# A change to a kernel

A Trainium2 kernel in raw Bass. Each change is traced through the code before it is run; then its result is given, and at the end why.

## The inputs

From the reference program:

~~~python
D_MODEL = 1024
BATCH = 1
SEQ = 512
DEPTH = 2
DEC_BATCH = 8
DEC_SEQ = 1
PAST_LEN = 2048
PAGE_SIZE = 128
N_A_LAYERS = DEPTH // 2
N_B_LAYERS = DEPTH - N_A_LAYERS
GLA_HEADS = 4
GLA_DK = D_MODEL // 2 // GLA_HEADS
GLA_DV = D_MODEL // GLA_HEADS
GLA_GATE_RANK = 16
GLA_GATE_NORM = 16.0
GLA_CHUNK = 64
MLA_HEADS = 8
MLA_Q_RANK = 3 * D_MODEL // 8
MLA_KV_RANK = D_MODEL // 4
MLA_NOPE = 64
MLA_ROPE = 32
MLA_QK = MLA_NOPE + MLA_ROPE
MLA_V = 64
ROPE_THETA = 10000.0
Q_BLOCK = 128
MOE_GROUPS = 4
MOE_EXP_PER_GROUP = 4
MOE_EXPERTS = MOE_GROUPS * MOE_EXP_PER_GROUP
MOE_TOP_K = 2
MOE_D_FF = D_MODEL // 4
NORM_EPS = 1e-6
kernel_name = 'yoco_gla_mla_hmoe_step'
F32 = jnp.float32
~~~

The reference program's inputs, by name, type and shape:

~~~text
x_prompt: float32 [1, 512, 1024]
x_sample: float32 [8, 1, 1024]
c_prompt: float32 [1, 1024]
c_sample: float32 [8, 1024]
state_gla: float32 [1, 8, 4, 128, 256]
cache_ckv: float32 [160, 128, 256]
cache_krope: float32 [160, 128, 32]
page_table: int32 [8, 16]
ada_w: float32 [2, 1024, 6144]
ada_b: float32 [2, 6144]
mix_norm: float32 [2, 1024]
ffn_norm: float32 [2, 1024]
gla_w_in: float32 [1, 1024, 3088]
gla_w_gate_up: float32 [1, 16, 512]
gla_b_gate: float32 [1, 512]
gla_out_norm: float32 [1, 256]
gla_w_out: float32 [1, 1024, 1024]
mla_w_dq: float32 [1, 1024, 384]
mla_q_lat_norm: float32 [1, 384]
mla_w_uq: float32 [1, 384, 768]
mla_q_norm: float32 [1, 96]
mla_w_out: float32 [1, 512, 1024]
kv_in_norm: float32 [1024]
kv_w_dkv: float32 [1024, 288]
kv_lat_norm: float32 [256]
kv_w_uk: float32 [256, 8, 64]
kv_w_uv: float32 [256, 8, 64]
kv_k_norm: float32 [96]
moe_w_group: float32 [2, 1024, 4]
moe_b_group: float32 [2, 4]
moe_w_router: float32 [2, 1024, 16]
moe_b_router: float32 [2, 16]
moe_w_gate: float32 [2, 16, 1024, 256]
moe_w_up: float32 [2, 16, 1024, 256]
moe_w_down: float32 [2, 16, 256, 1024]
~~~

## The kernel

This version passes the check below. Parts that the changes do not touch are left out, as marked.

~~~python
from contextlib import ExitStack, contextmanager
import numpy as np
import concourse.bass as bass
from concourse import mybir
F32 = mybir.dt.float32
I32 = mybir.dt.int32
U32 = mybir.dt.uint32
ALU = mybir.AluOpType
ACT = mybir.ActivationFunctionType
AX = mybir.AxisListType
P = 128
D = 1024
KD = D // P
NP, NS = 512, 8
T = NP + NS
HT = T // 2
QT = NP // P
EPS = 1e-6
GH, DK, DV, GR = 4, 128, 256, 16
C = 64
NC = NP // C
MH, NOPE, ROPE, MV = 8, 64, 32, 64
QK = NOPE + ROPE
QR, KVR = 384, 256
PAST, PAGE = 2048, 128
NPG = PAST // PAGE
PSL = 8
PROW = KVR + ROPE
NE, NG, NEG, FF = 16, 4, 4, 256
BIG = 1.0e30
# ... lines 31 to 33 left out
SLOTS = 4
# ... lines 35 to 39 left out
MIXN, FFNN, ADAB, GBIAS, ONORM, KVIN, QLAT, KVLAT, QNN, QNR, KNN, KNR = 0, 16, 32, 128, 132, 134, 142, 145, 147, 148, 149, 150
NVEC = 151
# ... lines 42 to 81 left out
FIRST = {}
_n = 0
for _s, _k in STAGES:
    FIRST[_s] = _n
    _n += _k
RING = {f"ada{j}": (j % SLOTS, j // SLOTS + 1) for j in range(24)}
# ... lines 88 to 97 left out
LAST_USE = {"ada20": 21, "ada21": 22, "ada22": 23, "ada23": 24}
# ... lines 99 to 101 left out
    LAST_USE[_name] = FIRST[_stage] + _k
# ... lines 103 to 109 left out
class Order:
# ... lines 111 to 116 left out
    def __call__(self, ins, sem=None, hold=True):
        sem = sem or self.own
        self.c[sem.name] = self.c.get(sem.name, 0) + 1
        ins.then_inc(sem, 1)
        if sem not in self.open:
# ... lines 122 to 124 left out
    def settle(self):
        for sem in self.open:
            self.eng.wait_ge(sem, self.value(sem))
        self.open = []
    @contextmanager
    def loop(self, trips, per):
        per = {s.name: k for s, k in per}
        start = dict(self.c)
        with self.eng.Fori(0, trips) as i:
            self.i, self.per = i, per
            yield i
            self.settle()
        self.i = None
        for name in set(self.c) | set(per):
            got = self.c.get(name, 0) - start.get(name, 0)
            assert got == per.get(name, 0), (name, got, per)
            self.c[name] = start.get(name, 0) + trips * got
def trunk_program(nc, io):
    with ExitStack() as ctx:
        def sb(name, shape, dt=F32):
            return ctx.enter_context(nc.sbuf_tensor(name, shape, dt))
        def sem(name):
            return ctx.enter_context(nc.semaphore(name))
        PS = ctx.enter_context(nc.psum_tensor("PS", [P, 8, 512], F32))
        CONST = sb("CONST", [P, NCONST])
        VEC = sb("VEC", [P, NVEC])
        WRT = sb("WRT", [P, 2, KD, NG + NE])
        BRT = sb("BRT", [P, 2, NG + NE])
        PTB = sb("PTB", [1, NS * NPG], I32)
        EPST = sb("EPST", [P, 1])
        CT = sb("CT", [P, KD, 1 + NS])
        IDX = sb("IDX", [P, NCH, NE], U32)
        HOLD = sb("HOLD", [1, 2])
        IDXO = sb("IDXO", [P, 1], U32)
        FLAG = sb("FLAG", [1, 1], I32)
        MOD = sb("MOD", [P, 2 * 6 * KD, 1 + NS])
        AM = sb("AM", [P, KD, 1 + NS])
        TS = sb("TS", [P, 2 * NS])
        RS = sb("RS", [P, 2, T])
        X = sb("X", [P, KD, T])
        H = sb("H", [P, KD, T])
        QB = sb("QB", [P, KD, T])
        O = sb("O", [P, KD, T])
        BE = sb("BE", [P, KD, T])
        VV = sb("VV", [P, 4096])
        VS = sb("VS", [NS, GH * DV])
        AT = sb("AT", [P, 1024])
        SST = sb("SST", [P, 3072])
        WB = sb("WB", [P, SLOTS, 4096])
        def ident(a=P, b=P, p=0, c=0):
            return CONST[p:p + a, ID + c:ID + c + b]
# ... lines 176 to 179 left out
        B = BE[:, 0:4, :]
        E = BE[:, 4:8, :]
        EF = E.rearrange("p a b -> p (a b)")
        HF = H[:, :, :].rearrange("p a b -> p (a b)")
        MROW = HF[0:32, 0:2048].rearrange("p (s n) -> p s n", s=SLOTS)
        MTURN = HF[:, 2048:2560].rearrange("p (s n c) -> p s n c", s=SLOTS, n=4)
# ... lines 186 to 196 stand in the diff
            return PS[0:m, 2 * s:2 * s + 2, 0:HT]
        psum_full, psum_free = sem("psum_full"), sem("psum_free")
        ring_full = [sem(f"ring_full{s}") for s in range(SLOTS)]
        consts_in, x_in, mla_consts_in = sem("consts_in"), sem("x_in"), sem("mla_consts_in")
        gate_up_in, pages_in = sem("gate_up_in"), sem("page_table_in")
        vec_order, act_order = sem("vec_order"), sem("act_order")
# ... lines 203 to 220 left out
        flag_ready = sem("flag_ready")
# ... lines 222 to 233 left out
        lat_ready, kr_ready, rope_ready = sem("lat_ready"), sem("kr_ready"), sem("rope_ready")
        sc_full, negmax_ready, exp_done, p_ready = sem("sc_full"), sem("negmax_ready"), sem("exp_done"), sem("p_ready")
# ... lines 236 to 241 stand in the diff
                                                                      sem("max_ready"), sem("max_full"),
                                                                      sem("shifted"), sem("p_exp"))
        sum_ready, sum_full, cpage_used, acc_full, acc_taken = (sem("sum_ready"), sem("sum_full"),
                                                                sem("cpage_used"), sem("acc_full"),
                                                                sem("acc_taken"))
        olat_ready, osam_full, y_ready = sem("olat_ready"), sem("osam_full"), sem("y_ready")
# ... lines 248 to 255 left out
        SCALE = float(QK) ** -0.5
# ... lines 257 to 261 left out
        QP, PR = (AT[:, 48 * i:48 * i + 48].rearrange("p (k s) -> p k s", k=6) for i in range(2))
        QL = AT[:, 96:224].rearrange("p (r s h) -> p r s h", r=2, s=NS)
        QRS = AT[0:ROPE, 224:288].rearrange("p (s h) -> p s h", s=NS)
        NEW, KRS, MX, LS, DG = AT[:, 288:352], AT[:, 352:480], AT[:, 480:544], AT[:, 544:608], AT[0:64, 608:672]
        OL = AT[:, 688:816].rearrange("p (r s h) -> p r s h", r=2, s=NS)
# ... lines 267 to 272 stand in the diff
        M1, M2, M3, X2 = (AT[:, 220 + 5 * i:225 + 5 * i] for i in range(4))
        W1, W2 = AT[:, 240:245], AT[:, 245:250]
# ... lines 275 to 292 left out
        NM, LN = TS[:, 0:2], TS[:, 2:4]
        block = ctx.enter_context(nc.Block())
        @block.sync
        def _(sp):
            sp.dma_start(CT[:, :, :], io["c"]).then_inc(consts_in, 16)
            sp.dma_start(VEC[:, :], io["vec"]).then_inc(consts_in, 16)
            def load(name, src, before=None, part=None):
                slot, use = RING[name]
                dst = WB[:, slot, :] if part is None else WB[:, slot, part[0]:part[1]]
                if before:
                    sp.wait_ge(psum_full, LAST_USE[before])
                sp.dma_start(dst, src).then_inc(ring_full[slot], 16)
            for j in range(SLOTS):
                load(f"ada{j}", io["ada"][0, j])
            sp.dma_start(X[:, :, :], io["x"]).then_inc(x_in, 16)
# ... lines 308 to 313 stand in the diff
                for s in range(SLOTS):
                    sp.wait_ge(psum_full, i * SLOTS + (s + 1 - SLOTS))
                    sp.dma_start(WB[:, s, :], io["ada"][bass.ds(i, 1), s].rearrange("a p n -> p (a n)"))\
                        .then_inc(ring_full[s], 16)
            for j, (name, before) in enumerate((("wq", "ada20"), ("wk", "ada21"), ("wv0", "ada22"), ("wv1", "ada23"),
                                                ("wr0", "wq"), ("wr1", "wk"), ("wo0", "wv0"), ("wo1", "wv1"))):
                load(name, io["gla"][j], before)
# ... lines 321 to 326 stand in the diff
                        sp.wait_ge(osam_full, 1)
                    else:
                        sp.wait_ge(psum_full, LAST_USE[before[2 + e]])
                    sp.dma_start(WB[:, 2 + e, 0:2048], dn[0, e]).then_inc(ring_full[2 + e], 16)
                with sp.Fori(1, NE // 2) as i:
                    for e in range(2):
# ... lines 333 to 336 left out
                        sp.dma_start(WB[:, 2 + e, 0:2048], dn[bass.ds(i, 1), e].rearrange("a p n -> p (a n)"))\
                            .then_inc(ring_full[2 + e], 16)
                o = ov[l]
                gun, dnn = gu.rearrange("i e p n -> (i e) p n"), dn.rearrange("i e p n -> (i e) p n")
                sp.wait_ge(flag_ready, l + 1)
                most = sp.value_load(FLAG[0:1, 0:1], min_val=0, max_val=T)
                with sp.If(most > CAP):
                    with sp.Fori(0, NE) as e:
                        for c in range(NCH - 1):
                            sp.wait_ge(o["go"], e * (NCH - 1) + (c + 1))
                            sp.dma_start(WB[:, 0, :], gun[bass.ds(e, 1)].rearrange("a p n -> p (a n)"))\
                                .then_inc(o["w_in"], 16)
                            sp.dma_start(WB[:, 2, 0:2048], dnn[bass.ds(e, 1)].rearrange("a p n -> p (a n)"))\
# ... lines 350 to 355 left out
            load("dq", io["dq"], part=(0, KD * QR))
# ... lines 357 to 362 stand in the diff
            sp.wait_ge(y_stored, 16)
            sp.wait_ge(stored, 16 * 3)
            for b in range(2):
# ... lines 366 to 372 stand in the diff
                if b >= 2:
# ... lines 374 to 387 left out
            pool.dma_start(SST[:, 0:NCONST2], io["const2"]).then_inc(mla_consts_in, 16)
            def experts(l):
                o, h = ov[l], HOLD[:, l:l + 1]
                def hold_wait(name, e, c, k):
                    pool.wait_ge(o["hold"], e * (2 * (NCH - 1)) + (2 * c + k + 1))
                    pool.wait_ge(o[name], e * (NCH - 1) + (c + 1))
                    nc.gpsimd.tensor_tensor(h, h, h, ALU.add).then_inc(o["hold"], 1)
# ... lines 395 to 405 left out
                for e in range(NE):
# ... lines 407 to 409 left out
                    pool.wait_ge(y_act, NE * l + e + 1)
                    pool.indirect_dma_start(io["outs"], bass.IndirectOffsetOnAxis(IDX[:, 0, e:e + 1], 0), YB[e % 2],
                                            None, bounds_check=2 * T - 1, oob_is_err=False)\
                        .then_inc(y_out[e % 2], 16)
                most = pool.value_load(FLAG[0:1, 0:1], min_val=0, max_val=T)
                with pool.If(most > CAP):
                    nc.gpsimd.memset(h, 0.0).then_inc(o["hold"], 1)
                    with pool.Fori(0, NE) as e:
                        for c in range(NCH - 1):
                            hold_wait("go", e, c, 0)
                            pool.indirect_dma_start(XG[0], None, io["rows"], bass.IndirectOffsetOnAxis(IDXO[:, 0:1], 0),
# ... lines 421 to 430 left out
            pool.wait_ge(lat_ready, 1)
# ... lines 432 to 457 stand in the diff
            mm = nc.tensor.matmul
            def slot_for(t):
                pe.wait_ge(psum_free, t.count())
# ... lines 461 to 463 left out
            def product(t, pairs, m=P, done=True):
# ... lines 465 to 469 left out
                last.then_inc(psum_full, 1)
# ... lines 471 to 475 left out
            with pe.Fori(0, 6) as i:
                for s in range(SLOTS):
                    pe.wait_ge(psum_free, i * SLOTS + (s + 1))
# ... lines 479 to 482 left out
                    last.then_inc(psum_full, 1)
# ... lines 484 to 503 left out
            for q in range(5):
# ... lines 505 to 510 left out
                last.then_inc(psum_full, 1)
            pe.wait_ge(decayed, 2)
            for q in range(QT):
                if q >= 2:
                    pe.wait_ge(prep_done, 2 * (q - 1))
                for h in range(GH):
                    nc.tensor.transpose(PS[:, q % 2, h * P:(h + 1) * P], QB[:, 4 + h, q * P:(q + 1) * P], ident())
                    for a in range(2):
                        sl = slice(q * P + a * C, q * P + (a + 1) * C)
# ... lines 520 to 522 left out
            for c in range(NC):
                q, lo = c // 2, C * (c % 2)
                if c == 0:
                    pe.wait_ge(prep_done, 2 * QT)
# ... lines 527 to 575 left out
            pe.wait_ge(psum_free, SLOTS + FIRST["r"] + 8)
# ... lines 577 to 581 left out
            def experts(l):
# ... lines 583 to 591 left out
                last.then_inc(psum_full, 1)
# ... lines 593 to 673 left out
                with pe.Fori(1, NE // 2) as i:
                    step(i, 0)
                    step(i, 1)
                hidden(NE // 2 - 1, 1)
                finish(NE // 2 - 1, 1)
                o = ov[l]
                most = pe.value_load(FLAG[0:1, 0:1], min_val=0, max_val=T)
                with pe.If(most > CAP):
                    for c in range(NCH - 1):
                        pe.wait_ge(o["table"], c + 1)
                        index_table(7).then_inc(o["table_full"], 1)
                    with pe.Fori(0, NE) as e:
# ... lines 686 to 727 left out
            pe.wait_ge(psum_free, SLOTS + t.n)
# ... lines 729 to 739 left out
            wukv = WB[:, RING["ukv"][0], :]
# ... lines 741 to 750 left out
            t = Turn("uv")
            for q in range(QT):
                s = slot_for(t)
                for k in range(2):
# ... lines 755 to 793 stand in the diff
                    lo = NOPE * (h % 2)
                    mm(PS[:, 3 * (h % 2), (r * 4 + h // 2) * 8:(r * 4 + h // 2) * 8 + 8],
                       wukv[lo:lo + NOPE, 2048 + (h // 2) * 256 + r * P:2048 + (h // 2) * 256 + (r + 1) * P],
                       QP[lo:lo + NOPE, h // 2, :], start=True, stop=True)
# ... lines 798 to 800 left out
            for h in range(MH):
                mm(PS[0:1, 2, h * 8:h * 8 + 8], const2(B64 + NOPE * (h % 2), 1), PR[:, h // 2, :],
                   start=True, stop=False)
# ... lines 804 to 827 stand in the diff
            mm(PS[:, 7, 0:64], const(ONE, P, 0, 64), DG, start=True, stop=True).then_inc(max_full, 1)
# ... lines 829 to 845 stand in the diff
                for r in range(2):
                    last = mm(PS[lo:lo + MV, 4, (h // 2) * 8:(h // 2) * 8 + 8],
                              wukv[:, 1024 + r * 512 + h * MV:1024 + r * 512 + (h + 1) * MV], OL[:, r, :, h],
                              start=(r == 0), stop=(r == 1))
            last.then_inc(osam_full, 1)
# ... lines 851 to 857 left out
        def _(act):
# ... lines 859 to 862 left out
            act.wait_ge(psum_free, SLOTS)
            with a.loop(6, [(mod_rows, SLOTS)]) as i:
                for s in range(SLOTS):
                    act.wait_ge(psum_full, i * SLOTS + (s + 1))
                    a(f(MROW[0:1 + NS, s, :], PS[0:1 + NS, 2 * s, :], ACT.Identity), mod_rows, hold=False)
            def rms(stage, n=1):
                t = Turn(stage)
                for j in range(n):
                    act.wait_ge(psum_full, t.count())
                    if j >= 2:
                        act.wait_ge(psum_free, SLOTS + t.n - 1)
# ... lines 874 to 878 left out
            act.wait_ge(psum_free, SLOTS + FIRST["gup"] + 4)
# ... lines 880 to 889 left out
            for n in range(8):
                act.wait_ge(psum_full, t.count())
                a(f(two(QB[:, n, :]), halves(t.slot()), ACT.Silu), silu_ready)
                t.n += 1
            def experts(l):
# ... lines 895 to 933 left out
                with a.loop(NE // 2 - 2, [(ht_ready, 2), (act_gated, 2), (y_act, 2)]) as j:
                    i = j + 2
                    step(i, 0)
                    step(i, 1)
                hidden(NE // 2 - 1, 1)
                output(NE // 2 - 1, 1)
                o = ov[l]
                most = act.value_load(FLAG[0:1, 0:1], min_val=0, max_val=T)
                with act.If(most > CAP):
                    with act.Fori(0, NE) as e:
                        for c in range(NCH - 1):
                            act.wait_ge(o["gu_full"], e * (NCH - 1) + (c + 1))
# ... lines 946 to 956 left out
                            .then_inc(pair_in[q % 2], 16)
# ... lines 958 to 977 stand in the diff
            act.wait_ge(shifted, 1)
            a(f(NEW, NEW, ACT.Exp))
            a(f(SC, SC, ACT.Exp), p_exp)
            experts(1)
        @block.vector
        def _(dve):
            v = Order(dve, vec_order)
            nv = nc.vector
            tt, ts, stt, cp, red = (nv.tensor_tensor, nv.tensor_scalar, nv.scalar_tensor_tensor, nv.tensor_copy,
                                    nv.tensor_reduce)
            def full(t):
                dve.wait_ge(psum_full, t.count())
# ... lines 990 to 1000 left out
            with v.loop(6, [(psum_free, SLOTS), (mod_turned, 4 * SLOTS)]) as i:
                for s in range(SLOTS):
                    dve.wait_ge(mod_rows, i * SLOTS + (s + 1))
# ... lines 1004 to 1016 left out
            def norm_modulate(stage, mod, gain):
# ... lines 1018 to 1024 left out
                for k in range(KD):
                    v(ts(H[:, k, 0:NP], H[:, k, 0:NP], AM[:, k, 0:1], MOD[:, mod + k, 0:1], ALU.mult, ALU.add),
                      h_ready, hold=False)
                v(tt(H[:, :, NP:T], H[:, :, NP:T], MOD[:, mod:mod + KD, 1:], ALU.add), h_ready)
            def residual(stage, mod):
                t = Turn(stage)
                for n in range(KD):
# ... lines 1032 to 1034 left out
                    v(stt(X[:, n, HT:NP], PS[:, 2 * s + 1, 0:NP - HT], g, X[:, n, HT:NP], ALU.mult, ALU.add),
                      hold=False)
# ... lines 1037 to 1060 left out
            for h in range(GH):
                v(nv.tensor_tensor_scan(E[:, h, 0:NP], const(SCAN, NP), B[:, h, 0:NP], 0.0, ALU.mult, ALU.add),
                  hold=False)
# ... lines 1064 to 1099 left out
            for b in range(NS):
# ... lines 1101 to 1104 left out
                for h in range(GH):
                    st = ST[:, b % 2, h * DV:(h + 1) * DV]
                    v(stt(st, st, B[:, h, NP + b:NP + b + 1],
                          PS[:, 2 * (b % 2) + h // 2, (h % 2) * DV:(h % 2 + 1) * DV], ALU.mult, ALU.add),
                      snew_ready, hold=False)
# ... lines 1110 to 1132 left out
            def experts(l):
# ... lines 1134 to 1162 left out
                for k in range(2):
                    v(ts(M1, CONST[:, TOK:TOK + 5], float(T * k), None, ALU.add))
                    v(tt(RK[k][:, :, 0, :], AK[k], M1.unsqueeze(2).to_broadcast([P, 5, NE]), ALU.mult))
                    v(cp(RK[k][:, :, 1, :], AK[k]))
                v(nv.memset(POS, 0.0))
                dve.wait_ge(pos_full, l + 1)
                v(cp(POS[:, 0:QT, :], PS[:, 0, 0:QT * NE].rearrange("p (q e) -> p q e", q=QT)), hold=False)
                v(cp(POS[0:NS, QT, :], PS[0:NS, 0, QT * NE:5 * NE]))
                v(red(M1[0:1, 0:1], PS[0:1, 1, 0:NE], AX.X, ALU.max))
                v(cp(FLAG[:, :], M1[0:1, 0:1]), flag_ready)
                for k in range(2):
                    v(tt(ATMP, AK[k], POS, ALU.mult))
                    v(red(PK[k], ATMP, AX.X, ALU.add))
                def one_hot_places(c, done):
                    for k in range(2):
                        v(ts(PC[k], PK[k], float(-CAP * c), None, ALU.add))
# ... lines 1179 to 1212 left out
                with v.loop(NE // 2 - 2, [(xt_ready, 2), (hid_ready, 2), (y_dve, 2)]) as j:
                    i = j + 2
                    step(i, 0)
                    step(i, 1)
                output(NE // 2 - 1, 1)
                v.settle()
                o = ov[l]
                most = dve.value_load(FLAG[0:1, 0:1], min_val=0, max_val=T)
                with dve.If(most > CAP):
                    w = Order(dve, o["table"])
                    for c in range(NCH - 1):
                        for k in range(2):
                            w(ts(PC[k], PK[k], float(-CAP * (c + 1)), None, ALU.add), more_step[l])
                            if CAP < P:
                                w(ts(M1, PC[k], float(CAP), 1024.0, ALU.is_ge, ALU.mult), more_step[l])
# ... lines 1228 to 1238 left out
                    with dve.Fori(0, NE) as e:
                        for c in range(NCH - 1):
                            n = e * (NCH - 1) + (c + 1)
                            cp(IDXO[:, :], IDX[:, c + 1, bass.ds(e, 1)]).then_inc(o["go"], 1)
                            dve.wait_ge(o["xt_full"], n)
                            cp(XT[0].rearrange("p (a k) n -> p a (k n)", a=2), PS[:, 0:2, :]).then_inc(o["xt"], 1)
# ... lines 1245 to 1247 left out
                            cp(HT_[0], PS[:, 4, 0:256]).then_inc(o["ht"], 1)
                            dve.wait_ge(o["down_full"], n)
                            cp(YB[0].rearrange("p (a n) -> p a n", a=2), PS[:, 5:7, :]).then_inc(o["y"], 1)
# ... lines 1251 to 1326 left out
            for n in range(6):
                r = normed()
                full(t)
                g, src = (KNN, O[:, n, :]) if n < 4 else (KNR, CKV[:, 2, :])
                v(stt(O[:, n, :], src, VEC[:, g:g + 1], r, ALU.mult, ALU.mult), psum_free)
            t = Turn("uv")
# ... lines 1333 to 1338 stand in the diff
                diag = PS[:, b, q * P:(q + 1) * P]
# ... lines 1340 to 1345 stand in the diff
                nk = (q + 1) * P
                if n + 1 < QT * MH:
                    if n >= 1:
                        dve.wait_ge(exp_done, n)
                    mask_max(n + 1)
                dve.wait_ge(exp_done, n + 1)
# ... lines 1352 to 1387 stand in the diff
            v(tt(SC, SC, SSQ, ALU.mult))
            SC4 = SC.rearrange("p (s g h) -> p s g h", s=NS, g=NPG)
            v(red(MX.rearrange("p (s h) -> p s h", s=NS), SC4.rearrange("p s g h -> p s h g"), AX.X, ALU.max))
# ... lines 1391 to 1400 left out
            v(red(LS.rearrange("p (s h) -> p s h", s=NS), SC4.rearrange("p s g h -> p s h g"), AX.X, ALU.add))
            v(tt(LS, LS, NEW, ALU.add), sum_ready)
# ... lines 1403 to 1419 stand in the diff
            v(cp(B[:, :, NP:T], PS[:, 4, 0:32].rearrange("p (k s) -> p k s", k=4)), attn_ready)
# ... lines 1421 to 1429 left out
def kernel(**inputs):
# ... lines 1431 to 1435 left out
    uq = w["mla_w_uq"][0].reshape(QR, MH, QK)
    uq = np.concatenate([uq[:, :, :NOPE].reshape(QR, -1), uq[:, :, NOPE:].reshape(QR, -1)], axis=1)
    dkv = w["kv_w_dkv"]
    dkv = np.concatenate([dkv[:, :KVR]] + [dkv[:, KVR:]] * 4, axis=1)
    uk, uv = w["kv_w_uk"].reshape(KVR, -1), w["kv_w_uv"].reshape(KVR, -1)
# ... lines 1441 to 1447 left out
    cache, cache_kr = w["cache_ckv"], w["cache_krope"]
    npool = cache.shape[0]
# ... lines 1450 to 1477 left out
    io, args = {}, {}
# ... lines 1479 to 1481 left out
        io[name] = nc.dram_tensor(f"in_{name}", a.shape, mybir.dt.from_np(a.dtype), kind="ExternalInput").ap()
    for name, shape in outs.items():
        io[name] = nc.dram_tensor(f"out_{name}", shape, F32, kind="ExternalOutput").ap()
# ... lines 1485 to 1492 left out
    sp = got["out_state_p"].reshape(P, GH, DV).transpose(1, 0, 2)[None, None]
# ... lines 1494 to 1496 left out
~~~

## The check

Each version is built for the chip and then run in the instruction-level simulator with its race detector on. The run must end, and the outputs must be finite and agree with the reference within bounds. A version can fail by a data race, a semaphore race, a deadlock, NaN or inf, wrong values, a read of memory that it has not written, or a refusal by the build. The simulator fills memory that was never written with NaN and refuses most reads of bytes that still belong to an earlier tile. The race detector takes semaphore waits and drains, with what follows from them, as order. Queue order serves between TensorE's matmuls and transposes, except in the row-tile case below; on another engine it does not order a compute instruction's write after an earlier compute instruction's read, whatever the distance. It also counts as data races, when nothing orders them, two engines on one PSUM bank and 32-partition quadrant, reads included; two matmuls from different row tiles of one tiling mode into one bank and quadrant; and two Pool instructions in which different Q7 cores both read or both write the same 16 partitions, the cores being counted from each operand's start partition. A wait on an engine's compute instruction covers its earlier compute instructions. Most reads of SBUF or PSUM bytes last written under another tensor's name are refused, padding included.

## Change 1, to the kernel above

~~~diff
--- before.py
+++ after.py
@@ -186,11 +186,11 @@
         V = VV[:, :].rearrange("p (t n) -> p t n", t=4)
         CKV = VV[:, 0:3 * T].rearrange("p (k t) -> p k t", k=3)
         VP = VV[:, 3 * T:3 * T + 2048].rearrange("p (k n) -> p k n", k=4)
-        KRT = VV[0:ROPE, 3 * T:3 * T + PSL * PAGE].rearrange("p (k n) -> p k n", k=PSL)
         S = SST[:, 0:1024]
         ST = SST[:, 1024:3072].rearrange("p (b n) -> p b n", b=2)
-        PG = SST[:, 0:PSL * PROW].rearrange("p (k n) -> p k n", k=PSL)
-        CN = SST[:, 0:PSL * KVR].rearrange("p (k n) -> p k n", k=PSL)
+        PG = WB[:, 1, 0:PSL * PROW].rearrange("p (k n) -> p k n", k=PSL)
+        KRT = WB[0:ROPE, 2, 0:PSL * PAGE].rearrange("p (k n) -> p k n", k=PSL)
+        CN = WB[:, 2, PSL * PAGE:PSL * (PAGE + KVR)].rearrange("p (k n) -> p k n", k=PSL)
         def two(ap):
             return ap.rearrange("p (a b) -> p a b", a=2)
         def halves(s, m=P):
@@ -236,6 +236,7 @@
         pt_full, pt_ready, pv_full, pv_done = sem("pt_full"), sem("pt_ready"), sem("pv_full"), sem("pv_done")
         qp_ready, ql_full, ql_ready = sem("qp_ready"), sem("ql_full"), sem("ql_ready")
         page_in = [sem(f"page_in{s}") for s in range(PSL)]
+        cpage_in = [sem(f"cpage_in{s}") for s in range(PSL)]
         page_used, scores_taken, kn_full, page_sq = (sem("page_used"), sem("scores_taken"), sem("kn_full"),
                                                      sem("page_sq"))
         ssq_ready, krstd_ready, max_ready, max_full, shifted, p_exp = (sem("ssq_ready"), sem("krstd_ready"),
@@ -267,6 +268,7 @@
         RLS, PNB, MC = AT[:, 816:880], AT[:, 880:944], AT[0:64, 672:673]
         SC, SSQ = HF[:, 0:1024], HF[:, 1024:2048]
         SQP = HF[:, 2048:4096].rearrange("p (b n) -> p b n", b=4)
+        ACC = HF[0:MH, 1024:3072].rearrange("p (s r n) -> p s r n", s=NS, r=2)
         LOG = AT[:, 0:100].rearrange("p (q n) -> p q n", q=5)
         GX, OHG, OH1, OH2, LE, TMP = (AT[:, 100 + 20 * i:120 + 20 * i].rearrange("p (q n) -> p q n", q=5)
                                       for i in range(6))
@@ -308,6 +310,7 @@
             sp.dma_start(CONST[:, :], io["const"]).then_inc(x_in, 16)
             sp.dma_start(WRT[:, :, :, :], io["router"]).then_inc(x_in, 16)
             sp.dma_start(BRT[:, :, :], io["router_b"].partition_broadcast(P)).then_inc(x_in, 16)
+            sp.dma_start(PTB[:, :], io["pages"]).then_inc(pages_in, 16)
             sp.dma_start(WGU, io["gate_up"]).then_inc(gate_up_in, 16)
             sp.dma_start(WG, io["gate_low"]).then_inc(gate_up_in, 16)
             with sp.Fori(1, 6) as i:
@@ -321,6 +324,8 @@
             def moe(l, before):
                 gu, dn = io["moe_gu"][l], io["moe_dn"][l]
                 for e in range(2):
+                    if l:
+                        sp.wait_ge(osam_full, 1)
                     sp.wait_ge(psum_full, LAST_USE[before[e]])
                     sp.dma_start(WB[:, e, :], gu[0, e]).then_inc(ring_full[e], 16)
                     if before[2 + e] == "ukv":
@@ -357,6 +362,26 @@
             load("uq", io["uq"], part=(0, 3 * MH * QK))
             load("ukv", io["ukv"], part=(0, 3072))
             load("mwo", io["mwo"], "dkv")
+            sp.wait_ge(pages_in, 16)
+            sp.wait_ge(psum_full, LAST_USE["uq"])
+            with sp.Fori(0, NS * NPG // PSL) as g:
+                for j in range(PSL):
+                    page = sp.value_load(PTB[0:1, bass.ds(g * PSL + j, 1)], min_val=0, max_val=io["npool"] - 1)
+                    sp.wait_ge(page_used, g * PSL + (j + 1))
+                    sp.dma_start(PG[:, j, :], io["cache_t"][bass.ds(page, 1)].rearrange("a p n -> p (a n)"))\
+                        .then_inc(page_in[j], 16)
+                    sp.dma_start(KRT[:, j, :], io["cache_kr"][bass.ds(page, 1)].rearrange("a p n -> p (a n)"))\
+                        .then_inc(page_in[j], 16)
+            for j in range(PSL):
+                page = sp.value_load(PTB[0:1, j:j + 1], min_val=0, max_val=io["npool"] - 1)
+                sp.dma_start(CN[:, j, :], io["cache"][bass.ds(page, 1)].rearrange("a p n -> p (a n)"))\
+                    .then_inc(cpage_in[j], 16)
+            with sp.Fori(1, NS * NPG // PSL) as g:
+                for j in range(PSL):
+                    page = sp.value_load(PTB[0:1, bass.ds(g * PSL + j, 1)], min_val=0, max_val=io["npool"] - 1)
+                    sp.wait_ge(cpage_used, g * PSL + (j + 1 - PSL))
+                    sp.dma_start(CN[:, j, :], io["cache"][bass.ds(page, 1)].rearrange("a p n -> p (a n)"))\
+                        .then_inc(cpage_in[j], 16)
             moe(1, ("mwo", "dq", "uq", "ukv"))
             sp.wait_ge(y_ready, 1)
             sp.dma_start(io["y"], X[:, :, :]).then_inc(y_stored, 16)
@@ -366,7 +391,6 @@
                 sp.wait_ge(st_out[b], 16 * NS // 2)
         @block.gpsimd
         def _(pool):
-            pool.dma_start(PTB[:, :], io["pages"]).then_inc(pages_in, 16)
             pool.wait_ge(exp_ready, 1)
             pool.wait_ge(state_ready, NC)
             for b in range(NS):
@@ -432,26 +456,6 @@
             pool.dma_start(io["ckv"], CKV[:, 0:2, :]).then_inc(stored, 16)
             pool.wait_ge(kr_ready, 1)
             pool.dma_start(io["kr"], CKV[0:ROPE, 2, :]).then_inc(stored, 16)
-            pool.wait_ge(pages_in, 16)
-            with pool.Fori(0, NS * NPG // PSL) as g:
-                for j in range(PSL):
-                    page = pool.value_load(PTB[0:1, bass.ds(g * PSL + j, 1)], min_val=0, max_val=io["npool"] - 1)
-                    pool.wait_ge(page_used, g * PSL + (j + 1))
-                    pool.dma_start(PG[:, j, :], io["cache_t"][bass.ds(page, 1)].rearrange("a p n -> p (a n)"))\
-                        .then_inc(page_in[j], 16)
-                    pool.dma_start(KRT[:, j, :], io["cache_kr"][bass.ds(page, 1)].rearrange("a p n -> p (a n)"))\
-                        .then_inc(page_in[j], 16)
-            pool.wait_ge(page_used, NS * NPG + PSL)
-            for j in range(PSL):
-                page = pool.value_load(PTB[0:1, j:j + 1], min_val=0, max_val=io["npool"] - 1)
-                pool.dma_start(CN[:, j, :], io["cache"][bass.ds(page, 1)].rearrange("a p n -> p (a n)"))\
-                    .then_inc(page_in[j], 16)
-            with pool.Fori(1, NS * NPG // PSL) as g:
-                for j in range(PSL):
-                    page = pool.value_load(PTB[0:1, bass.ds(g * PSL + j, 1)], min_val=0, max_val=io["npool"] - 1)
-                    pool.wait_ge(cpage_used, g * PSL + (j + 1 - PSL))
-                    pool.dma_start(CN[:, j, :], io["cache"][bass.ds(page, 1)].rearrange("a p n -> p (a n)"))\
-                        .then_inc(page_in[j], 16)
             experts(1)
         @block.tensor
         def _(pe):
@@ -755,39 +759,7 @@
                     last = mm(PS[:, 2 * s, :], CKV[:, k, q * P:(q + 1) * P],
                               wukv[:, 1024 + k * 512:1536 + k * 512], start=(k == 0), stop=(k == 1))
                 last.then_inc(psum_full, 1)
-            def scores(n):
-                q, h = n // MH, n % MH
-                nk = (q + 1) * P
-                if n == 0:
-                    pe.wait_ge(psum_free, SLOTS + FIRST["uv"] + 4)
-                if n >= 2:
-                    pe.wait_ge(exp_done, n - 1)
-                lo, lr = NOPE * (h % 2), ROPE * (h % 4)
-                mm(PS[:, n % 2, 0:nk], QB[lo:lo + NOPE, h // 2, q * P:(q + 1) * P], O[lo:lo + NOPE, h // 2, 0:nk],
-                   start=True, stop=False)
-                mm(PS[:, n % 2, 0:nk], QB[lr:lr + ROPE, 4 + h // 4, q * P:(q + 1) * P],
-                   O[lr:lr + ROPE, 4 + h // 4, 0:nk], start=False, stop=True).then_inc(sc_full, 1)
-            scores(0)
-            for n in range(QT * MH):
-                q, h = n // MH, n % MH
-                if n + 1 < QT * MH:
-                    scores(n + 1)
-                pe.wait_ge(p_ready, n + 1)
-                if n >= 2:
-                    pe.wait_ge(pt_ready, n - 1)
-                for k in range(q + 1):
-                    last = nc.tensor.transpose(PS[:, 2 + n % 2, k * P:(k + 1) * P],
-                                               EF[:, 512 * (n % 2) + k * P:512 * (n % 2) + (k + 1) * P], ident())
-                last.then_inc(pt_full, 1)
-                pe.wait_ge(pt_ready, n + 1)
-                if n >= 2:
-                    pe.wait_ge(pv_done, n - 1)
-                lo = MV * (h % 2)
-                for k in range(q + 1):
-                    last = mm(PS[lo:lo + MV, 4 + n % 2, 0:P], VP[:, k, h * MV:(h + 1) * MV],
-                              EF[:, 1024 + 512 * (n % 2) + k * P:1024 + 512 * (n % 2) + (k + 1) * P],
-                              start=(k == 0), stop=(k == q))
-                last.then_inc(pv_full, 1)
+            pe.wait_ge(psum_free, SLOTS + FIRST["uv"] + 4)
             pe.wait_ge(qp_ready, 2)
             for r in range(2):
                 for h in range(MH):
@@ -804,24 +776,57 @@
                 last = mm(PS[0:1, 2, h * 8:h * 8 + 8], const2(B32 + ROPE * (h % 4), 1), PR[:, 4 + h // 4, :],
                           start=False, stop=True)
             last.then_inc(ql_full, 1)
-            pe.wait_ge(ql_ready, 5)
-            with pe.Fori(0, NS) as i:
-                for j in range(NPG):
-                    g, sl = j // PSL, j % PSL
-                    pe.wait_ge(page_in[sl], i * 64 + (32 * g + 32))
-                    if sl == 0:
-                        pe.wait_ge(scores_taken, i * 2 + (g + 1))
-                    pe.wait_ge(page_used, i * NPG + (j + 5))
-                    out = PS[:, 4 + g, sl * 8:sl * 8 + 8]
-                    for r in range(2):
-                        mm(out, PG[:, sl, r * P:(r + 1) * P],
-                           QL[:, r, bass.ds(i, 1), :].rearrange("p a h -> p (a h)"), start=(r == 0), stop=False)
-                    mm(out, KRT[:, sl, :], QRS[:, bass.ds(i, 1), :].rearrange("p a h -> p (a h)"),
-                       start=False, stop=True)
-                    for r in range(2):
-                        last = mm(PS[:, j % 4, :], PG[:, sl, r * P:(r + 1) * P], wukv[:, r * 512:(r + 1) * 512],
-                                  start=(r == 0), stop=(r == 1))
-                    last.then_inc(kn_full, 1)
+            pe.wait_ge(ql_ready, 6)
+            def scores(n):
+                q, h = n // MH, n % MH
+                nk = (q + 1) * P
+                if n >= 2:
+                    pe.wait_ge(exp_done, n - 1)
+                lo, lr = NOPE * (h % 2), ROPE * (h % 4)
+                mm(PS[:, n % 2, 0:nk], QB[lo:lo + NOPE, h // 2, q * P:(q + 1) * P], O[lo:lo + NOPE, h // 2, 0:nk],
+                   start=True, stop=False)
+                mm(PS[:, n % 2, 0:nk], QB[lr:lr + ROPE, 4 + h // 4, q * P:(q + 1) * P],
+                   O[lr:lr + ROPE, 4 + h // 4, 0:nk], start=False, stop=True).then_inc(sc_full, 1)
+            def page_scores(g):
+                i, sl = g // NPG, g % PSL
+                pe.wait_ge(page_in[sl], 32 * (g // PSL + 1))
+                if sl == 0 and g // PSL >= 8:
+                    pe.wait_ge(scores_taken, g // PSL - 7)
+                if g >= 2:
+                    pe.wait_ge(page_sq, g - 1)
+                out = PS[:, 5, 8 * (g % 64):8 * (g % 64) + 8]
+                for r in range(2):
+                    mm(out, PG[:, sl, r * P:(r + 1) * P], QL[:, r, i, :], start=(r == 0), stop=False)
+                mm(out, KRT[:, sl, :], QRS[:, i, :], start=False, stop=True)
+                for r in range(2):
+                    last = mm(PS[:, 6 + g % 2, :], PG[:, sl, r * P:(r + 1) * P], wukv[:, r * 512:(r + 1) * 512],
+                              start=(r == 0), stop=(r == 1))
+                last.then_inc(kn_full, 1)
+            scores(0)
+            for n in range(QT * MH):
+                q, h = n // MH, n % MH
+                if n + 1 < QT * MH:
+                    scores(n + 1)
+                page_scores(4 * n)
+                page_scores(4 * n + 1)
+                pe.wait_ge(p_ready, n + 1)
+                if n >= 2:
+                    pe.wait_ge(pt_ready, n - 1)
+                for k in range(q + 1):
+                    last = nc.tensor.transpose(PS[:, 2 + n % 2, k * P:(k + 1) * P],
+                                               EF[:, 512 * (n % 2) + k * P:512 * (n % 2) + (k + 1) * P], ident())
+                last.then_inc(pt_full, 1)
+                page_scores(4 * n + 2)
+                page_scores(4 * n + 3)
+                pe.wait_ge(pt_ready, n + 1)
+                if n >= 1:
+                    pe.wait_ge(pv_done, n)
+                lo = MV * (h % 2)
+                for k in range(q + 1):
+                    last = mm(PS[lo:lo + MV, 4, 0:P], VP[:, k, h * MV:(h + 1) * MV],
+                              EF[:, 1024 + 512 * (n % 2) + k * P:1024 + 512 * (n % 2) + (k + 1) * P],
+                              start=(k == 0), stop=(k == q))
+                last.then_inc(pv_full, 1)
             pe.wait_ge(max_ready, 1)
             nc.tensor.transpose(PS[0:64, 6, 0:P], MX, ident()).then_inc(max_full, 1)
             pe.wait_ge(max_ready, 2)
@@ -829,17 +834,18 @@
             pe.wait_ge(sum_ready, 1)
             mm(PS[:, 6, 0:64], const(ONE), LS, start=True, stop=True)
             mm(PS[:, 6, 64:128], const(ONE, P, 0, 1), NEW[0:1, :], start=True, stop=True).then_inc(sum_full, 1)
-            with pe.Fori(0, NS) as i:
-                pe.wait_ge(acc_taken, i + 1)
-                for j in range(NPG):
-                    g, sl = j // PSL, j % PSL
-                    pe.wait_ge(page_in[sl], i * 32 + (16 * g + 16 + 32 * NS * NPG // PSL))
-                    for r in range(2):
-                        last = mm(PS[:, r, 0:8], CN[:, sl, r * P:(r + 1) * P], HF[:, bass.ds(i * 128 + j * 8, 8)],
-                                  start=(j == 0), stop=(j == NPG - 1), skip_group_check=True)
-                    last.then_inc(cpage_used, 1)
-                pe.wait_ge(cpage_used, i * NPG + NPG)
-                pe.sem_inc(acc_full, 1)
+            for g in range(NS * NPG):
+                i, j, sl = g // NPG, g % NPG, g % PSL
+                pe.wait_ge(cpage_in[sl], 16 * (g // PSL + 1))
+                last = mm(PS[0:MH, i // 2, (i % 2) * KVR:(i % 2 + 1) * KVR], HF[:, g * MH:(g + 1) * MH], CN[:, sl, :],
+                          start=(j == 0), stop=(j == NPG - 1))
+                last.then_inc(cpage_used, 1)
+            for i in range(NS):
+                pe.wait_ge(acc_taken, i // 2 + 1)
+                for r in range(2):
+                    last = nc.tensor.transpose(PS[:, 5, r * 64 + i * MH:r * 64 + (i + 1) * MH], ACC[:, i, r, :],
+                                               ident(MH, MH))
+            last.then_inc(acc_full, 1)
             pe.wait_ge(olat_ready, 1)
             for h in range(MH):
                 lo = MV * (h % 2)
@@ -958,20 +964,25 @@
             experts(0)
             for stage, n in (("kvnorm", 1), ("ckvnorm", 1), ("norm2", 1), ("cqnorm", 1), ("qss", 6), ("kss", 6)):
                 rms(stage, n)
-            for n in range(QT * MH):
+            def probs(n):
                 nk = (n // MH + 1) * P
                 act.wait_ge(negmax_ready, n + 1)
                 if n >= 2:
                     act.wait_ge(pt_full, n - 1)
                 a(f(EF[:, 512 * (n % 2):512 * (n % 2) + nk], PS[:, n % 2, 0:nk], ACT.Exp, bias=NM[:, n % 2:n % 2 + 1],
-                    scale=SCALE, accum_out=LN[:, n % 2:n % 2 + 1]), exp_done)
-            with a.loop(NS, [(act_order, NPG), (page_sq, NPG)]) as i:
-                for j in range(NPG):
-                    act.wait_ge(kn_full, i * NPG + (j + 1))
-                    act.wait_ge(page_used, i * NPG + (j + 5))
-                    a(f(SQP[:, j % 4, :], PS[:, j % 4, :], ACT.Square), hold=False)
-                    a(f(RS[:, 0, 0:ROPE], PG[:, j % PSL, KVR:PROW], ACT.Square,
-                        accum_out=KRS[:, bass.ds(i * NPG + j, 1)]), page_sq)
+                    scale=SCALE, accum_out=LN[:, n % 2:n % 2 + 1]), exp_done, hold=False)
+            def page_squares(g):
+                act.wait_ge(kn_full, g + 1)
+                act.wait_ge(page_used, g + 5)
+                a(f(RS[:, 0, 0:ROPE], PG[:, g % PSL, KVR:PROW], ACT.Square, accum_out=KRS[:, g:g + 1]))
+                a(f(SQP[:, g % 4, :], PS[:, 6 + g % 2, :], ACT.Square), page_sq, hold=False)
+            probs(0)
+            for n in range(QT * MH):
+                if n + 1 < QT * MH:
+                    probs(n + 1)
+                for g in range(4 * n, 4 * n + 4):
+                    page_squares(g)
+            a.settle()
             act.wait_ge(ssq_ready, 1)
             a(f(SSQ, SSQ, ACT.Ln, bias=EPST[:, 0:1], scale=1.0 / QK))
             a(f(SSQ, SSQ, ACT.Exp, scale=-0.5), krstd_ready)
@@ -1333,6 +1344,20 @@
             for q in range(QT):
                 s = full(t)
                 v(cp(VP[:, q, :], PS[:, 2 * s, :]), psum_free)
+            v(ts(QP[:, 0:4, :], QB[:, 0:4, NP:T], VEC[:, KNN:KNN + 1], None, ALU.mult), hold=False)
+            v(ts(QP[:, 4:6, :], QB[:, 4:6, NP:T], VEC[:, KNR:KNR + 1], None, ALU.mult), qp_ready)
+            v(stt(PR, QB[:, 0:6, NP:T], SCALE * QK, O[:, 0:6, NP:T], ALU.mult, ALU.mult), qp_ready)
+            v(nv.memset(NEW, -BIG))
+            dve.wait_ge(ql_full, 1)
+            for r in range(2):
+                for u in range(2):
+                    v(ts(QL[:, r, :, u:MH:2], PS[:, 3 * u, r * 32:(r + 1) * 32].rearrange("p (h s) -> p s h", h=4),
+                         SCALE, None, ALU.mult), ql_ready)
+            v(ts(QRS, PS[0:ROPE, 1, 0:64].rearrange("p (h s) -> p s h", h=MH), SCALE, None, ALU.mult), ql_ready)
+            v(cp(NEW[0:1, :].rearrange("p (s h) -> p s h", s=NS), PS[0:1, 2, 0:64].rearrange("p (h s) -> p s h", h=MH)),
+              ql_ready)
+            for n in range(PSL):
+                v(cp(TS[:, n:n + 1], EPST[:, :]), page_used)
             def mask_max(n):
                 q, b = n // MH, n % 2
                 dve.wait_ge(sc_full, n + 1)
@@ -1340,6 +1365,15 @@
                 v(tt(diag, diag, const2(CAUS), ALU.add))
                 v(red(NM[:, b:b + 1], PS[:, b, 0:(q + 1) * P], AX.X, ALU.max))
                 v(ts(NM[:, b:b + 1], NM[:, b:b + 1], -SCALE, None, ALU.mult), negmax_ready)
+            def page_sums(g):
+                dve.wait_ge(page_sq, g + 1)
+                v(red(SSQ[:, g * MH:(g + 1) * MH], SQP[:, g % 4, :].rearrange("p (h d) -> p h d", h=MH),
+                      AX.X, ALU.add), page_used, hold=False)
+                if g % PSL == PSL - 1:
+                    m = g // PSL
+                    dve.wait_ge(kn_full, g + 1)
+                    v(cp(SC[:, m * 64:(m + 1) * 64], PS[:, 5, (m % 8) * 64:(m % 8 + 1) * 64]), scores_taken,
+                      hold=False)
             mask_max(0)
             for n in range(QT * MH):
                 q, h, b = n // MH, n % MH, n % 2
@@ -1352,36 +1386,18 @@
                 v(nv.reciprocal(LN[:, b:b + 1], LN[:, b:b + 1]))
                 pb = EF[:, 512 * b:512 * b + nk]
                 v(ts(pb, pb, LN[:, b:b + 1], None, ALU.mult), p_ready)
+                page_sums(4 * n)
                 dve.wait_ge(pt_full, n + 1)
                 if n >= 2:
                     dve.wait_ge(pv_full, n - 1)
                 v(cp(EF[:, 1024 + 512 * b:1024 + 512 * b + nk], PS[:, 2 + b, 0:nk]), pt_ready)
+                page_sums(4 * n + 1)
+                page_sums(4 * n + 2)
                 dve.wait_ge(pv_full, n + 1)
                 lo = MV * (h % 2)
-                v(cp(B[lo:lo + MV, h // 2, q * P:(q + 1) * P], PS[lo:lo + MV, 4 + b, 0:P]), pv_done)
-            v(ts(QP[:, 0:4, :], QB[:, 0:4, NP:T], VEC[:, KNN:KNN + 1], None, ALU.mult), hold=False)
-            v(ts(QP[:, 4:6, :], QB[:, 4:6, NP:T], VEC[:, KNR:KNR + 1], None, ALU.mult), qp_ready)
-            v(stt(PR, QB[:, 0:6, NP:T], SCALE * QK, O[:, 0:6, NP:T], ALU.mult, ALU.mult), qp_ready)
-            v(nv.memset(NEW, -BIG))
-            dve.wait_ge(ql_full, 1)
-            for r in range(2):
-                for u in range(2):
-                    v(ts(QL[:, r, :, u:MH:2], PS[:, 3 * u, r * 32:(r + 1) * 32].rearrange("p (h s) -> p s h", h=4),
-                         SCALE, None, ALU.mult), ql_ready)
-            v(ts(QRS, PS[0:ROPE, 1, 0:64].rearrange("p (h s) -> p s h", h=MH), SCALE, None, ALU.mult), ql_ready)
-            v(cp(NEW[0:1, :].rearrange("p (s h) -> p s h", s=NS), PS[0:1, 2, 0:64].rearrange("p (h s) -> p s h", h=MH)))
-            for n in range(2):
-                v(cp(TS[:, n:n + 1], EPST[:, :]), scores_taken)
-            for n in range(PSL):
-                v(cp(TS[:, n:n + 1], EPST[:, :]), page_used)
-            with v.loop(NS, [(page_used, NPG), (scores_taken, 2)]) as i:
-                for j in range(NPG):
-                    dve.wait_ge(page_sq, i * NPG + (j + 1))
-                    v(red(SSQ[:, bass.ds(i * 128 + j * 8, 8)], SQP[:, j % 4, :].rearrange("p (h d) -> p h d", h=MH),
-                          AX.X, ALU.add), page_used)
-                    if j % PSL == PSL - 1:
-                        g = j // PSL
-                        v(cp(SC[:, bass.ds(i * 128 + g * 64, 64)], PS[:, 4 + g, 0:64]), scores_taken)
+                v(cp(B[lo:lo + MV, h // 2, q * P:(q + 1) * P], PS[lo:lo + MV, 4, 0:P]), pv_done)
+                page_sums(4 * n + 3)
+            v.settle()
             v(tt(SSQ.rearrange("p (n h) -> p n h", h=MH), SSQ.rearrange("p (n h) -> p n h", h=MH),
                  KRS.unsqueeze(2).to_broadcast([P, NS * NPG, MH]), ALU.add), ssq_ready)
             dve.wait_ge(krstd_ready, 1)
@@ -1403,17 +1419,15 @@
             dve.wait_ge(sum_full, 1)
             v(nv.reciprocal(RLS, PS[:, 6, 0:64]))
             v(cp(PNB, PS[:, 6, 64:128]))
-            v(cp(TS[:, 0:1], EPST[:, :]), acc_taken)
-            with v.loop(NS, [(vec_order, 1), (acc_taken, 1)]) as i:
-                dve.wait_ge(acc_full, i + 1)
-                for r in range(2):
-                    v(cp(OL[:, r, bass.ds(i, 1), :].rearrange("p a h -> p (a h)"), PS[:, r, 0:8]),
-                      acc_taken if r else None)
+            for i in range(0, NS, 2):
+                dve.wait_ge(cpage_used, NPG * (i + 2))
+                v(cp(ACC[:, i:i + 2, :, :].rearrange("p s r n -> p (s r n)"), PS[0:MH, i // 2, :]), acc_taken)
+            dve.wait_ge(acc_full, 1)
             P3 = PNB.rearrange("p (s h) -> p s h", s=NS)
             M3X = MX.rearrange("p (s h) -> p s h", s=NS)
             for r in range(2):
                 v(tt(M3X, P3, CKV[:, r, NP:T].unsqueeze(2).to_broadcast([P, NS, MH]), ALU.mult))
-                v(tt(OL[:, r, :, :], OL[:, r, :, :], M3X, ALU.add))
+                v(tt(OL[:, r, :, :], PS[:, 5, r * 64:(r + 1) * 64].rearrange("p (s h) -> p s h", s=NS), M3X, ALU.add))
                 v(tt(OL[:, r, :, :], OL[:, r, :, :], RLS.rearrange("p (s h) -> p s h", s=NS), ALU.mult),
                   olat_ready if r else None)
             dve.wait_ge(osam_full, 1)
~~~

### Trace

1. Hunks in order.
- `PG` moves from SST to WB slot 1; `KRT` and `CN` move to WB slot 2 (columns 0:1024 and 1024:3072).
- New semaphores `cpage_in[0..7]`.
- New `ACC = HF[0:8, 1024:3072]`, over `SSQ` and `SQP[:, 0:2]`.
- The `PTB` load moves from Pool to SP.
- `moe(1)` waits `osam_full` before the gate/up loads.
- The page loads move to SP behind `psum_full >= LAST_USE["uq"]`; the wait `page_used >= NS*NPG+PSL` is dropped.
- PE: the `ql` block runs first, `ql_ready` 5 becomes 6; `page_scores` is interleaved with `scores` (banks 5, 6, 7); PV uses bank 4 only.
- PE: the `CN` products go to `PS[0:8, i//2]`, then transposes to bank 5.
- ACT: `probs` and `page_squares` interleaved, with `hold=False`.
- DVE: the QP/QL block and the eight seeding copies to `TS` move ahead of the loop; `page_sums` is new; `ACC` copies; `OL` is read from bank 5.

2. WB slots. `moe(1, ("mwo", "dq", "uq", "ukv"))` pairs `before[e]` with slot e: mwo 0, dq 1, uq 2, ukv 3. So `PG` replaces dq and `KRT`/`CN` replace uq. The SP wait on `LAST_USE["uq"]` covers uq, and dq if its stage comes earlier on PE; the stage list is left out. Sizes: `PG` 8×288 = 2304 ≤ 4096; `CN` ends at 3072. `KRT` and `CN` are disjoint, which accounts for the dropped `page_used` wait. The first `CN` DMAs follow the uq wait in SP program order. Expert loads into slots 1 and 2 come after `osam_full`, which PE raises after every `CN` matmul.

3. Page ring. SP, page g, waits `page_used >= g+1`. DVE seeds 8, then `page_sums(g)` adds one, so value g+1 means `page_sums(g-8)` done. That followed `page_sq >= g-7`, the SQP square of page g-8, which followed `kn_full >= g-7`; a wait on it covers the earlier `PG` read on ACT. `page_in[sl]` gets 32 per round and PE waits `32*(g//8+1)`: 32 for g=0, 512 for g=127. Slot reuse is ordered. ACT waits `page_used >= g+5`, meaning `page_sums(g-4)` has read `SQP[:, g%4]`. Banks 6/7: PE waits `page_sq >= g-1`, the square of page g-2 in the same bank.

4. Do the seeding copies clobber anything? `TS[:, 0:8]` overlaps `NM` and `LN`. They now run before `mask_max(0)` writes `NM`, and they are held `v(...)` calls; `LN` is written by `probs(0)` after `negmax_ready >= 1`, which comes later on DVE. Values are overwritten before use.

5. `ql_ready`: 4 + 1 + 1 = 6 increments, PE waits 6. The sixth is the read of bank 2, so banks 0 to 3 are free when `scores(0)` writes bank 0. The `ql` matmuls follow `psum_free >= SLOTS + FIRST["uv"] + 4`.

6. Deadlock, trip n=0. PE: `scores(0)`, `scores(1)`, pages 0 and 1, wait `p_ready >= 1`. ACT: `probs(0)`, `probs(1)` (needs `negmax_ready >= 2`; DVE issues `mask_max(1)` before `exp_done >= 1`), squares 0 to 3. DVE raises `p_ready`, runs `page_sums(0)`, waits `pt_full`. PE transposes, issues pages 2 and 3 (`page_sq >= 1, 2`), waits `pt_ready`. Middle trip n=1: `probs(2)` waits `pt_full >= 1` and `negmax_ready >= 3`; DVE gives the latter after `exp_done >= 1` and `sc_full >= 3`. PE's page 4 needs `page_sq >= 3`, issued on ACT before `probs(2)`. PE's page 6 needs `page_sq >= 5`, after `probs(2)`, which depends only on `scores(2)`, already issued. At n=16, page 64 waits `scores_taken >= 1`, long given. No cycle forms.

7. Bank 5. PE writes page g at columns `8*(g%64)` of `PS[:, 5]`, all 128 partitions. DVE, in `page_sums(7)`, reads `PS[:, 5, 0:64]` after `kn_full >= 8`. What orders that read against the PE write of page 8, columns 64:72 of the same bank? `page_scores(8)` has `sl == 0` but `g // PSL = 1`, so the `scores_taken` wait is skipped (`>= 8` is required). Its other waits are `page_in[0] >= 64` and `page_sq >= 7`.
- `page_in[0] >= 64` follows SP's `page_used >= 9`, that is `page_sums(0)`.
- Last DVE-derived waits on PE before page 8, in trip n=1: `pt_ready >= 2`, `pv_done >= 1`. In `scores(3)`: `exp_done >= 2`, behind `negmax_ready >= 2`.
- DVE order in trip n=1: `p_ready` 2, `page_sums(4)`, `pt_ready` 2, sums 5 and 6, `pv_done` 2, `page_sums(7)`. The bank 5 read comes after all the points PE has waited on.

8. The other direction: does the DVE read wait for page 8? It waits `page_sq >= 8`, `kn_full >= 8` and `pv_full >= 2`. On PE, `pv_full` 2 is raised at the end of trip 1, before `scores(3)` and `page_scores(8)`. `page_sq >= 8` is the square of page 7, behind no later PE work than `kn_full >= 8`. So the matmuls of pages 8 and 9 and the DVE copy of block 0 are unordered both ways; PE next meets DVE at `p_ready >= 3`, after page 9. The Trainium skill, PSUM — Partial Sum Buffer, states that two engines on one bank and quadrant collide even at disjoint columns, and the check counts that pairing as a data race. The old code alternated banks 4 and 5 under a `scores_taken` wait on every block. The same pattern recurs at every block; at g=64 the wait for `scores_taken >= 1` covers block 0, not block 7.

9. ACT neighbours. `page_squares` writes `RS[:, 0, 0:ROPE]` in a held call each page; how `hold` settles lies in lines left out. `probs(n+1)` writes `LN[:, b]`, last read by the DVE scaling of trip n-1; the wait `pt_full >= n` follows `p_ready >= n`. Bank 4: PE waits `pv_done >= n` before PV of trip n, closing the single-bank use.

10. Tail, briefly. Groups i and i+1 share bank `i//2` one after the other; the second `start` clears bits, not data, and the first group is finished. DVE reads bank `i//2` after `cpage_used >= 16(i+2)` while PE is on the next bank. All 128 `CN` matmuls precede the transposes. `ACC` overwrites `SSQ` after `tt(SC, SC, SSQ)` on DVE and writes the bytes before PE reads them (`acc_taken >= i//2+1`). The transposes land at `r*64 + i*8`, matching `(s h)`, and DVE reads after `acc_full >= 1`.

11. Weighing. Counts, values and slot reuse close. The bank 5 conflict between `page_scores(8)` on PE and the `SC` copy in `page_sums(7)` on DVE has no ordering wait on any schedule and arrives at trips n=1 and 2 of the attention loop, before anything in the tail. The forecast is a data race reported as a PSUM bank conflict on bank 5.

Verdict before the run: it fails with a data race (chance of passing: 4 in 100).

### Result

The version failed with a data race.

~~~text
PsumBankConflict: PSUM bank conflict (core 0): DVE READ(PS) and the earlier PE WRITE(PS) both use PSUM bank 5, partitions 0-31, and nothing orders them: the earlier instruction is PE instruction #1884 and engine DVE is only synchronized with PE instructions through #1880.
Prior Instruction I-3353 :  PE Matmult out=[dt.float32@PS_set+2624:[[4096, 128], [1, 8]]] in=[dt.float32@AT_set+160:[[1024, 128], [1, 8]], dt.float32@WB_set+4224:[[16384, 128], [1, 128]]] start_tensor_calc=False stop_tensor_calc=False tile_size=(128, 128) tile_position=(0, 0) 
Current Instruction I-8208 : DVE TensorCopy wait:S[kn_full]>=8 out=[dt.float32@H_set:[[4160, 128], [1, 64]]] in=[dt.float32@PS_set+2560:[[4096, 128], [1, 64]]]  update:S[scores_taken]++1
~~~

## Trying a fix

Steps 7 and 8 found this: the PE write at PS+2624 is page 8's `out`, bank 5 columns 64:72; the DVE read at PS+2560, after `kn_full` 8, is block 0's copy. Every block must wait for the preceding copy, since alternate columns still share the bank.

~~~diff
--- before.py
+++ after.py
@@ -791,6 +791,6 @@
                 i, sl = g // NPG, g % PSL
                 pe.wait_ge(page_in[sl], 32 * (g // PSL + 1))
-                if sl == 0 and g // PSL >= 8:
-                    pe.wait_ge(scores_taken, g // PSL - 7)
+                if sl == 0 and g >= PSL:
+                    pe.wait_ge(scores_taken, g // PSL)
                 if g >= 2:
                     pe.wait_ge(page_sq, g - 1)
~~~

Page 8m now waits for `scores_taken` m, the copy of block m-1. That copy ends DVE trip 2m-1 and needs only pages and `pv_full` that PE has issued before trip 2m, so no cycle forms. The last block's copy precedes the tail through `max_ready`. Banks 4, 6 and 7 already have their waits. What remains is a second fault in the moved SP loads, the tail or left-out lines, hidden by this early stop. Chance of passing: 77 in 100.

The patched version failed with a data race.

~~~text
RaceCondition: Single-core race (core 0)
WRITE(FLAG) without proper synchronization with prior op READ(FLAG) which is Pool_sequencer instruction #118, but this WRITE is only synchronized with Pool_sequencer instructions through #117.
Prior Instruction I-1050 :  PL TensorLoad out=[R[Pool_tmp_load_FLAG_1049]] in=[dt.int32@FLAG_set:[[1, 1], [1, 1]]] 
Current Instruction I-9402 : DVE TensorCopy wait:S[vec_order]>=293 out=[dt.int32@FLAG_set:[[1, 1], [1, 1]]] in=[dt.float32@AT_set+220:[[1024, 1], [1, 1]]]  update:S[flag_ready]++1
~~~

### A second try, on top of the first

The first fault is gone: the bank 5 report is replaced by one it hid. The prior line is Pool's `value_load` of `FLAG`, sequencer instruction #118, in `experts(0)`. The current line is DVE's `cp(FLAG[:, :], ...)`, evidently in `experts(1)`, whose order reaches only #117. The kernel above issued the page DMAs from Pool after that load, so `page_in`, then PE's `kn_full`, ordered DVE behind it. The change removed them and put the `PTB` load early on SP; Pool's remaining later DMAs raise `stored`, printed only in SP's closing wait. SP, PE and ACT read `FLAG` too, but their own later page or attention work reaches DVE. One repair is a Pool signal after `experts(0)`. Issuing `PTB` after the `kr` store supplies it through SP's existing `pages_in` wait, also covering the overflow branch.

~~~diff
--- before.py
+++ after.py
@@ -311,5 +311,4 @@
             sp.dma_start(WRT[:, :, :, :], io["router"]).then_inc(x_in, 16)
             sp.dma_start(BRT[:, :, :], io["router_b"].partition_broadcast(P)).then_inc(x_in, 16)
-            sp.dma_start(PTB[:, :], io["pages"]).then_inc(pages_in, 16)
             sp.dma_start(WGU, io["gate_up"]).then_inc(gate_up_in, 16)
             sp.dma_start(WG, io["gate_low"]).then_inc(gate_up_in, 16)
@@ -457,4 +456,5 @@
             pool.wait_ge(kr_ready, 1)
             pool.dma_start(io["kr"], CKV[0:ROPE, 2, :]).then_inc(stored, 16)
+            pool.dma_start(PTB[:, :], io["pages"]).then_inc(pages_in, 16)
             experts(1)
         @block.tensor
~~~

DVE's write now follows Pool's `FLAG` read through `pages_in`, the SP page DMAs, `page_in` and `kn_full`. The count stays 16. Pool needs `lat_ready` and `kr_ready`, likely raised from weights SP loads before it waits, so no cycle should form. The page loads stay on SP. The run had already passed attention and reached the second router; the rest of `experts(1)`, with Pool entering it earlier, is the remaining risk. Chance of passing: 85 in 100.

The patched version passed the check.

The run confirms both patches together, on the simulator and not on a chip. The first was also run alone and met the `FLAG` race; the second was not run without the first. The last cures the `FLAG` fault. It gives up the `PTB` load on SP: page loads now wait until Pool passes `kr_ready`. Try 1 gave up overlap: page 8m waits for the previous block's copy. Its "needs only pages and `pv_full`" is false: the copy also waits `page_sq` from ACT, and DVE reaches it only after that trip's `sc_full`, `exp_done` and `pt_full` waits. PE has issued what these need before trip 2m as well, so no cycle forms. That `lat_ready` and `kr_ready` need none of the page loads rests on left-out lines; the passing run met no deadlock there. Try 2's "remaining later DMAs raise `stored`" omits `y_out` in `experts(1)`.

## Why change 1 failed

The rule comes from the first message and the Trainium skill, PSUM — Partial Sum Buffer, which agree: two engines on one bank and quadrant collide, even at disjoint columns. Before the change `PS[:, 4 + g, ...]` alternated banks under a `scores_taken` wait per block. By that page a chip is harmed whenever the two accesses overlap in time: status 1004, wrong reads (not run).

The second fault's rule: a register load of a flag is a read, so another engine's next write of the flag needs a wait that follows from that load itself or from something the reading queue did after it.

The trace in hindsight. Steps 7 and 8 decided the first fault.

Step 6, "depends only on `scores(2)`", is false: `probs(2)` also waits `pt_full >= 1` and `negmax_ready >= 3`, and the latter follows DVE's trip 0, with `pv_full >= 1` and `page_sq >= 4`. No cycle results.

Step 8, "recurs at every block", holds for blocks 0 to 14; no page follows block 15.

Step 2 (dq's stage before uq's) and step 9 (how `hold` settles) rested on left-out lines. The patched version keeps those waits and writes and passed. Step 2 also credits the dropped `page_used` wait to `KRT` and `CN` alone: in the old kernel `CN` lay over `PG` in SST, and the wait can go because `PG` now has its own slot too.

The trace missed the second fault. Step 1 lists the loads that leave Pool, but no step asks which order they had carried for Pool's earlier reads.

To carry over. When a change packs successive matmul outputs into columns of one PSUM bank while another engine copies earlier columns out, check that each copy is ordered against the next matmul into that bank and 32-partition quadrant, not just against the one that reuses its columns. When it moves DMAs to another queue, check which earlier reads of the old queue their semaphores had ordered.
